# A change to a kernel

A Trainium2 kernel in raw Bass. Each change is traced through the code before it is run; then its result is given, and at the end why.

## The inputs

From the reference program:

~~~python
D_MODEL = 1024
BATCH = 1
SEQ = 512
DEPTH = 2
CHUNK = 64
SC_WIDTH = D_MODEL // 2
SC_KERNEL = 3
GLA_HEADS = 4
GLA_DK = D_MODEL // 2 // GLA_HEADS
GLA_DV = D_MODEL // GLA_HEADS
GLA_RANK = 16
GLA_GATE_NORM = 16.0
CF_KERNEL = 31
MLP_HIDDEN = 4 * D_MODEL
EPS = 1e-6
GLA_KEY = GLA_HEADS * GLA_DK
GLA_VAL = GLA_HEADS * GLA_DV
AB_SPLIT = (SC_WIDTH, SC_WIDTH, SC_WIDTH, GLA_KEY, GLA_KEY, GLA_VAL, GLA_VAL, GLA_RANK)
AB_IN = sum(AB_SPLIT)
AB_MIX = SC_WIDTH + GLA_VAL
kernel_name = "hybrid_shortconv_gla_conformer_trunk"
_drawn_inputs = setup_inputs
def setup_inputs(seed: int = 0) -> dict:
    key = jax.random.key(seed)
    ks = iter(jax.random.split(key, 32))
    ne = (DEPTH + 1) // 2
    no = DEPTH // 2
    D = D_MODEL
    def nrm(shape, scale):
        return jax.random.normal(next(ks), shape, jnp.float32) * scale
    def gain(shape):
        return 1.0 + nrm(shape, 0.02)
    return {
        "x": nrm((BATCH, SEQ, D), 1.0),
        "norm_mix_pre": gain((DEPTH, D)),
        "norm_mix_post": gain((DEPTH, D)),
        "norm_mlp_pre": gain((DEPTH, D)),
        "norm_mlp_post": gain((DEPTH, D)),
        "ab_w_in": nrm((ne, D, AB_IN), D ** -0.5),
        "gla_w_gk2": nrm((ne, GLA_RANK, GLA_KEY), GLA_RANK ** -0.5),
        "gla_b_gk2": nrm((ne, GLA_KEY), 0.01),
        "sc_w_conv": nrm((ne, SC_KERNEL, SC_WIDTH), SC_KERNEL ** -0.5),
        "gla_norm_g": gain((ne, GLA_DV)),
        "ab_w_out": nrm((ne, AB_MIX, D), AB_MIX ** -0.5),
        "cf_w_pw1": nrm((no, D, 2 * D), D ** -0.5),
        "cf_b_pw1": nrm((no, 2 * D), 0.01),
        "cf_w_dw": nrm((no, CF_KERNEL, D), CF_KERNEL ** -0.5),
        "cf_b_dw": nrm((no, D), 0.01),
        "cf_ln_g": gain((no, D)),
        "cf_ln_b": nrm((no, D), 0.01),
        "cf_w_pw2": nrm((no, D, D), D ** -0.5),
        "cf_b_pw2": nrm((no, D), 0.01),
        "mlp_w1": nrm((DEPTH, D, MLP_HIDDEN), D ** -0.5),
        "mlp_w2": nrm((DEPTH, MLP_HIDDEN, D), MLP_HIDDEN ** -0.5),
    }
def setup_inputs(seed=0):
    import zlib
    import numpy as np
    out = dict(_drawn_inputs(seed))
    spreads = {}
    factors = {'norm_mix_post': 2.914,
     'norm_mlp_pre': 3.347,
     'norm_mlp_post': 10.866,
     'gla_b_gk2': 8.0,
     'gla_norm_g': 5.177,
     'cf_b_pw1': 8.0,
     'cf_b_dw': 5.486,
     'cf_ln_g': 24.762,
     'cf_ln_b': 49.831,
     'cf_b_pw2': 35.471}
    for name, (base, spread) in spreads.items():
        noise = np.random.default_rng([zlib.crc32(name.encode()), seed]).standard_normal(out[name].shape)
        drawn = base * np.exp(spread * noise) if base else spread * noise
        out[name] = __import__('jax').numpy.asarray(drawn.astype(out[name].dtype))
    for name, factor in factors.items():
        out[name] = (out[name] * factor).astype(out[name].dtype)
    return out
~~~

## The kernel

This version passes the check below. Parts that the changes do not touch are left out, as marked.

~~~python
from contextlib import ExitStack
import concourse.bass as bass
import numpy as np
from concourse import mybir
P = 128
D = 1024
T = 512
KT = D // P
CHUNK = 64
HEADS = 4
DK = D // 2 // HEADS
DV = D // HEADS
# ... lines 13 to 16 left out
HID = 4 * D
HT = HID // P
EPS = 1e-6
CP = T // P
# ... lines 21 to 24 left out
VEC, _at = {}, 0
for _name, _n in VEC_SIZES:
    VEC[_name] = _at
    _at += _n
NVEC = _at
STAGES = [("in_proj", 36), ("out_proj", 12), ("up0", 32), ("down0", 32), ("pw1", 16), ("pw2", 8),
          ("up1", 32), ("down1", 32)]
FIRST, _at = {}, 0
for _name, _n in STAGES:
    FIRST[_name] = _at
    _at += _n
STEPS = dict(STAGES)
TOTAL_STEPS = _at
RING = 4
AHEAD = 3
def build(nc, x_t, w_in, w_gk2, b_gk2, w_out, w_pw1, w_pw2, w_up, w_down, vecs, squares, masks, out_t):
# ... lines 41 to 43 left out
    with ctx:
        def sb(name, shape, dt=fp32):
            return ctx.enter_context(nc.sbuf_tensor(name, shape, dt))
        def sem(name):
            return ctx.enter_context(nc.semaphore(name))
        x = sb("x", [P, KT, T])
        raw = [sb(f"raw{i}", [P, D]) for i in range(RING)]
        w_hi = [sb(f"w_hi{i}", [P, D], f32r) for i in range(RING)]
        w_lo = [sb(f"w_lo{i}", [P, D], f32r) for i in range(RING)]
        h_hi = sb("h_hi", [P, KT, T], f32r)
        h_lo = sb("h_lo", [P, KT, T], f32r)
        y = sb("y", [P, KT, T])
        vec = sb("vec", [P, NVEC])
        sq_const = sb("sq_const", [P, 3, P])
        mask = sb("mask", [P, LEVELS * CHUNK + P], u8)
# ... lines 59 to 65 stand in the diff
            pass
        m_hl = sb("m_hl", [P, RING, 2, T], f32r)
        with ExitStack() as over:
            def mx(name, shape):
                return over.enter_context(nc.sbuf_tensor(name, shape, fp32))
            y_a = mx("y_a", [P, SCW // P, T])
            o = mx("o", [P, 2 * HEADS, T])
            q = mx("q", [P, HEADS, T])
            k = mx("k", [P, HEADS, T])
            b = mx("b", [P, HEADS, T])
            v = mx("v", [P, CP, HEADS * DV])
        with ExitStack() as over:
            def mx(name, shape):
                return over.enter_context(nc.sbuf_tensor(name, shape, fp32))
# ... lines 80 to 96 left out
        ones = sq_const[:, 0, :]
        ident = sq_const[:, 1, :]
        tri = sq_const[:, 2, :]
        ps = ctx.enter_context(nc.psum_tensor("ps", [P, 8, 512], fp32))
# ... lines 101 to 106 stand in the diff
        s_x = [sem(f"s_x{i}") for i in range(KT)]
        s_x_again = sem("s_x_again")
        s_raw = [sem(f"s_raw{i}") for i in range(RING)]
        s_whi = sem("s_whi")
        s_wlo = sem("s_wlo")
        s_pe = {n: sem(f"s_pe_{n}") for n, _ in STAGES}
        s_free = sem("s_free")
        s_hhi = sem("s_hhi")
        s_hlo = sem("s_hlo")
        s_xsq = sem("s_xsq")
# ... lines 117 to 123 stand in the diff
        s_yn = sem("s_yn")
        s_xnew = sem("s_xnew")
        s_out = sem("s_out")
# ... lines 127 to 165 left out
        def narrow_step_done(step):
            g, j = divmod(step, 4)
            return 7 * g + (j + 1 if j < 3 else 7)
# ... lines 169 to 175 stand in the diff
        ORDER = [n for n, _ in STAGES]
        @block.sync
        def _(sp):
            def narrow_group(w, g0, col, i=None, n=0):
                for j in range(4):
                    step = g0 + j if i is None else None
                    src = w[256 * j:256 * j + 256, bass.ds(col, 512)].rearrange("(a p) n -> p a n", p=P)
                    if i is None:
                        if step >= RING:
                            sp.wait_ge(s_wlo, step - RING + 1)
# ... lines 186 to 192 stand in the diff
            sp.dma_start(sq_const[:, :, :], squares).then_inc(s_const, 16)
            sp.dma_start(mask_in, masks).then_inc(s_const, 16)
            sp.dma_start(w_lr[:, :, :], w_in[:, 4608:4624].rearrange("(a p) n -> p a n", p=P)).then_inc(s_lr_in, 16)
            sp.dma_start(wgk2[0:RANK, :], w_gk2).then_inc(s_gk_in, 16)
            sp.dma_start(wgk2[RANK:RANK + 1, :], b_gk2).then_inc(s_gk_in, 16)
            for g in range(1, 9):
                narrow_group(w_in, 4 * g, cols[g])
            def wide(stage, w, row0, k0, k1):
                base = FIRST[stage]
                with sp.Fori(k0 // 4, k1 // 4) as i:
                    for s in range(4):
                        row = sp.snap(i * 512 + (row0 + s * P))
                        sp.wait_ge(s_wlo, i * 4 + (base + s - RING + 1))
                        sp.dma_start(raw[s][:, :], w[bass.ds(row, P), :]).then_inc(s_raw[s], 16)
            wide("out_proj", w_out, SCW, 0, 8)
            wide("out_proj", w_out, -8 * P, 8, 12)
            sp.wait_ge(s_op, CP)
            sp.dma_start(x[:, :, :], x_t.rearrange("(a p) n -> p a n", p=P)).then_inc(s_x_again, 16)
# ... lines 211 to 220 left out
            for m in range(KT):
                sp.wait_ge(s_xnew, 3 * KT + m + 1)
                sp.dma_start(out_t[m * P:(m + 1) * P, :], x[:, m, :]).then_inc(s_out, 16)
            sp.wait_ge(s_out, 16 * KT)
        @block.gpsimd
        def _(pool):
            with pool.Fori(0, TOTAL_STEPS // RING) as i:
# ... lines 228 to 232 left out
        def _(act):
            def w_high(step):
                s = step % RING
                act.wait_ge(s_raw[s], 16 * (step // RING + 1))
                if step >= RING:
# ... lines 238 to 244 stand in the diff
                nc.scalar.activation(w_hi[s][:, :], raw[s][:, :], ACT.Copy).then_inc(s_whi, 1)
            def m_high(src, kk, ready, slot_free):
                if ready is not None:
                    act.wait_ge(*ready)
# ... lines 249 to 264 stand in the diff
                if m < 3:
                    w_high(m)
# ... lines 267 to 278 stand in the diff
                    act.wait_ge(s_sp, 1)
                    nc.scalar.activation(softp, softp, ACT.Exp, scale=-1.0).then_inc(s_sp, 1)
                    act.wait_ge(s_sp, 2)
                    nc.scalar.activation(softp, softp, ACT.Ln, bias=1.0).then_inc(s_sp, 1)
                if n == 10:
                    act.wait_ge(s_bp, 1)
                    nc.scalar.activation(b[:, :, :], ps[:, 4:8, :], ACT.Copy).then_inc(s_b, 1)
# ... lines 286 to 295 left out
                if n == 22:
                    act.wait_ge(s_kdp, 1)
                    nc.scalar.activation(kd_tok[:, :, :], ps[:, 4:8, :], ACT.Copy).then_inc(s_kd, 1)
                if n in (21, 25):
                    for t in range(4):
                        c = t + (4 if n == 25 else 0)
                        act.wait_ge(s_free, 16 + c + 1)
                        nc.scalar.activation(gate[:, c, :], gate[:, c, :], ACT.Silu).then_inc(s_silu, 1)
                if n in (25, 27, 29, 31):
                    c = (n - 25) // 2
                    act.wait_ge(s_op, c + 1)
                    nc.scalar.activation(o[:, :, c * P:(c + 1) * P],
                                         ps[:, 4:6, :].rearrange("p a (c n) -> p (a c) n", n=P), ACT.Copy).then_inc(s_o, 1)
                if n == 32:
                    act.wait_ge(s_o, CP)
# ... lines 311 to 313 left out
                if n == 34:
                    act.wait_ge(s_oss, 1)
                    nc.scalar.activation(q[:, :, :], ps[:, 4:8, :], ACT.Sqrt, bias=eps, scale=1.0 / DV).then_inc(s_osqrt, 1)
            def wide_stage(stage, tiles, mid0, ready, first=0):
# ... lines 318 to 326 stand in the diff
            def close(stage, o_idx, pre):
                post = 2 * o_idx - 1
# ... lines 329 to 336 stand in the diff
            wide_stage("out_proj", lambda kk: out_tiles[kk], 0,
                       lambda kk: (s_mid, 2) if kk < 8 else (s_mid, 2 + kk - 7))
            close("out_proj", 1, ("mlp_pre", 0))
            def mlp(layer):
                up, down = f"up{layer}", f"down{layer}"
                o_idx = 1 if layer == 0 else 3
                mid_done = 6 if layer == 0 else 6 + HT + KT
# ... lines 344 to 352 stand in the diff
                    for n in range(8):
                        s = (n + AHEAD) % RING
                        act.wait_ge(s_raw[s], i * 32 + 16 * ((u0 + n + AHEAD) // RING + 1))
                        if n == 0:
                            act.wait_ge(s_pe[up], i * 14)
                        else:
                            act.wait_ge(s_pe[up], i * 14 + narrow_step_done(n - 1))
                        nc.scalar.activation(w_hi[s][:, :], raw[s][:, :], ACT.Copy).then_inc(s_whi, 1)
                for kk in range(4):
                    w_high(d0 + kk + AHEAD)
                    m_high(mid[:, kk + 3, :], kk + 3, (s_mid, mid_done + kk + 4), (s_pe[down], kk) if kk else None)
                with act.Fori(1, 7) as i:
                    for c in range(4):
                        s = (c + AHEAD) % RING
                        act.wait_ge(s_raw[s], i * 16 + 16 * ((d0 + c + AHEAD) // RING + 1))
                        act.wait_ge(s_pe[down], i * 4 + c)
                        nc.scalar.activation(w_hi[s][:, :], raw[s][:, :], ACT.Copy).then_inc(s_whi, 1)
                        act.wait_ge(s_mid, i * 4 + (mid_done + c + 4))
# ... lines 371 to 377 stand in the diff
                close(down, o_idx + 1, ("mix_pre", KT) if layer == 0 else None)
# ... lines 379 to 387 stand in the diff
                        act.wait_ge(s_free, FREED["pw1"] + 8 * (c // 4) + t + 1)
                        nc.scalar.activation(sg[:, t, :], sg[:, t, :], ACT.Sigmoid, bias=vcol("b_pw1", KT + c)).then_inc(s_sig, 1)
            for m in range(KT):
# ... lines 391 to 393 left out
                nc.scalar.activation((acc if m == 0 else work[m % 2])[:, :], d[:, m, :], ACT.Square).then_inc(s_lnsq, 1)
            act.wait_ge(s_lnp, 2)
            nc.scalar.activation(rs[:, :], ps[:, 1, :], ACT.Sqrt, bias=eps, scale=1.0 / D).then_inc(s_lnroot, 1)
            def silu_tile(m):
                act.wait_ge(s_z, m + 1)
                nc.scalar.activation(act_d[:, m, :], d[:, m, :], ACT.Silu, bias=vcol("ln_b", m),
                                     scale=vcol("ln_g", m)).then_inc(s_mid, 1)
            mid0 = 6 + HT
            for m in range(3):
                silu_tile(m)
                m_high(act_d[:, m, :], m, (s_mid, mid0 + m + 1), None)
            q0 = FIRST["pw2"]
            for kk in range(KT):
                w_high(q0 + kk + AHEAD)
                if kk + 3 < KT:
                    silu_tile(kk + 3)
                    m_high(act_d[:, kk + 3, :], kk + 3, (s_mid, mid0 + kk + 4), (s_pe["pw2"], kk) if kk else None)
            close("pw2", 3, ("mlp_pre", KT))
            mlp(1)
        @block.tensor
        def _(pe):
            PASSES = ((0, 0), (1, 0), (0, 1))
            def h(kk, part):
# ... lines 417 to 458 stand in the diff
                    last.then_inc(s_lrp, 1)
# ... lines 460 to 466 stand in the diff
                if n == 9:
                    pe.wait_ge(s_g, CP)
                    for hd in range(HEADS):
                        for t in range(CP):
                            last = nc.tensor.matmul(ps[:, 4 + hd, t * P:(t + 1) * P], g_tok[:, t, hd * P:(hd + 1) * P], tri,
                                                    start=True, stop=True)
                    last.then_inc(s_bp, 1)
                if n in (11, 12):
# ... lines 475 to 480 stand in the diff
                                                    q[:, hd, c * P:(c + 1) * P], start=True, stop=True)
                    last.then_inc(s_sc, 1)
                if 14 <= n < 14 + LEVELS:
# ... lines 484 to 486 left out
                    for hd in range(HEADS):
                        for c in range(CP):
                            at = (hd * CP + c) * CHUNK
                            last = nc.tensor.matmul(ps[:, 4 + 2 * (lv % 2) + hd // 2, at % 512:at % 512 + CHUNK],
                                                    k_lv[:, hd, c * P:(c + 1) * P], q_lv[:, at:at + CHUNK],
                                                    start=True, stop=True)
                    last.then_inc(s_sc, 1)
                if n == 21:
                    pe.wait_ge(s_qk, 2 * LEVELS + 2)
                    pe.wait_ge(s_pred, LEVELS + 3)
                    for c in range(CP):
                        for hd in range(HEADS):
                            last = nc.tensor.transpose(ps[:, 4 + c, hd * P:(hd + 1) * P], k[:, hd, c * P:(c + 1) * P], ident)
                    last.then_inc(s_kdp, 1)
                def chunk_update(c):
                    if c == 0:
                        pe.wait_ge(s_kd, 1)
                        pe.wait_ge(s_free, 16)
# ... lines 505 to 507 left out
                    for hd in range(HEADS):
                        at = hd * DV
                        last = nc.tensor.matmul(ps[:, 6 + hd // 2, at % 512:at % 512 + DV], kd_tok[r, c // 2, hd * P:(hd + 1) * P],
                                                v[r, c // 2, at:at + DV], start=True, stop=True)
                    last.then_inc(s_u, 1)
                def outputs(c):
# ... lines 514 to 517 left out
                    pe.wait_ge(s_state, HEADS * (2 * c + 1))
                    for hd in range(HEADS):
                        for w in range(2):
                            at = (2 * hd + w) * P
                            bank, at = 4 + at // 512, at % 512
                            col = hd * DV + w * P
                            for ch in (2 * c, 2 * c + 1):
                                off = (ch % 2) * CHUNK
                                last = nc.tensor.matmul(ps[:, bank, at + off:at + off + CHUNK], v[:, c, col:col + P],
                                                        scores[:, hd * CP + c, off:off + CHUNK], start=True, stop=(ch == 0))
                                if ch:
                                    last = nc.tensor.matmul(ps[:, bank, at + off:at + off + CHUNK], states[:, ch % RING, col:col + P],
                                                            q[:, hd, ch * CHUNK:(ch + 1) * CHUNK], start=False, stop=True)
                    last.then_inc(s_op, 1)
# ... lines 532 to 537 left out
                    outputs(3)
                if n == 33:
                    pe.wait_ge(s_oadd, 1)
# ... lines 541 to 552 stand in the diff
                        pe.wait_ge(s_mlo, mlo0 + k0 + c + 1)
# ... lines 554 to 567 stand in the diff
            f = FREED["out_proj"]
# ... lines 569 to 584 stand in the diff
                                     lambda m: i * 8 + (fu + 4 * half + m + 1))
                mlo0 = 12 if layer == 0 else 12 + HT + KT
                wide_block(down, 0, lambda m: fd + m + 1, mlo0, start=True)
# ... lines 588 to 601 stand in the diff
            pe.wait_ge(s_lnadd, KT - 1)
            pe.wait_ge(s_free, FREED["pw2"] - 6)
            nc.tensor.matmul(ps[:, 1, :], ones, acc[:, :], start=True, stop=True).then_inc(s_lnp, 1)
            f2 = FREED["pw2"] - 8
            m2 = 12 + HT
# ... lines 607 to 613 stand in the diff
            def h_low(m, o_idx, gain):
                dve.wait_ge(s_hhi, KT * o_idx + m + 1)
                nc.vector.scalar_tensor_tensor(h_lo[:, m, :], x[:, m, :], gain, h_hi[:, m, :].bitcast(fp32),
                                               ALU.mult, ALU.subtract).then_inc(s_hlo, 1)
# ... lines 618 to 659 stand in the diff
                    nc.vector.memset(scores, 0.0).then_inc(s_pred, 1)
                if n == 8:
                    for m in range(4):
                        evac("in_proj", 1, m, k[:, m, :], 0)
                    for t in range(CP):
                        dve.wait_ge(s_sp, 3)
                        nc.vector.scalar_tensor_tensor(g_tok[:, t, :], ps[:, 4 + t, :], 0.0, softp[:, t, :],
                                                       ALU.min, ALU.subtract).then_inc(s_g, 1)
                if n in (12, 16):
# ... lines 669 to 675 stand in the diff
                        evac("in_proj", n // 4 - 1, m, gate[:, c, :], 0)
                if n == 28:
                    for m in range(4):
                        evac("in_proj", 6, m, y_a[:, m, :], 0)
                if n == 32:
                    for m in range(4):
                        evac("in_proj", 7, m, work[m % 2][:, :], 0)
                        dve.wait_ge(s_free, 28 + m + 1)
                        nc.vector.tensor_tensor(sc_p[:, m, :], work[m % 2][:, :], y_a[:, m, :], ALU.mult).then_inc(s_scv, 1)
                if n in (12, 13):
# ... lines 686 to 689 left out
                    nc.vector.copy_predicated(scores[:, 8 * half:8 * half + 8, :], dm,
                                              ps[:, 4 + 2 * half:6 + 2 * half, :].rearrange("p a (c i) -> p (a c) i", i=P)).then_inc(s_pred, 1)
# ... lines 692 to 705 left out
                if 0 <= lp < LEVELS:
# ... lines 707 to 710 left out
                    for bank in range(2):
# ... lines 712 to 714 left out
                        last = nc.vector.copy_predicated(dst, mk, src)
# ... lines 716 to 763 left out
                if n == 34:
# ... lines 765 to 770 left out
                    for w in range(2):
                        nc.vector.tensor_tensor(gv[:, :, w, :], gv[:, :, w, :], q[:, :, :], ALU.mult).then_inc(s_ors, 1)
                    for w in range(2):
                        dve.wait_ge(s_ors, 2 + w)
                        nc.vector.scalar_tensor_tensor(ov[:, :, w, :], ov[:, :, w, :], vcol("gla_g", w), gv[:, :, w, :],
                                                       ALU.mult, ALU.mult).then_inc(s_mid, 1)
# ... lines 777 to 782 left out
            for m in range(4):
                evac("in_proj", 8, m, work[m % 2][:, :], 0)
                dve.wait_ge(s_free, 32 + m + 1)
                dve.wait_ge(s_scv, 4 + 3 * m + 3)
                nc.vector.tensor_tensor(y_a[:, m, :], y_a[:, m, :], work[m % 2][:, :], ALU.mult).then_inc(s_mid, 1)
# ... lines 788 to 791 left out
            def close(stage, o_idx, gain, gain0, pre, pre0, bias):
                post = 2 * o_idx - 1
                for m in range(KT):
                    dve.wait_ge(s_pe[stage], wide_bank_done(stage, m))
# ... lines 796 to 807 stand in the diff
                        h_low(m - 1, o_idx, vcol(pre, pre0 + m - 1))
                        if m > 1:
# ... lines 810 to 816 stand in the diff
                mid_done = 6 if layer == 0 else 6 + HT + KT
                mhi0 = 12 if layer == 0 else 12 + HT + KT
                f_up = FREED[up]
                def evac_group(half, i=None, tile0=0):
                    at = (lambda c, per: c) if i is None else (lambda c, per: i * per + c)
                    g0 = tile0 // 4
                    for m in range(4):
                        dve.wait_ge(s_pe[up], at(narrow_bank_done(g0, m), 14))
                        nc.vector.tensor_tensor(work[m % 2][:, :], ps[:, 4 * half + m, :], rs[:, :], ALU.mult).then_inc(s_free, 1)
                        dve.wait_ge(s_free, at(f_up + tile0 + m + 1, 8))
# ... lines 827 to 833 stand in the diff
                    m_low(mid[:, kk, :], kk, mhi0 + kk + 1)
                with dve.Fori(1, 4) as i:
                    evac_group(0, i, 0)
                    evac_group(1, i, 4)
                m_low(mid[:, 3, :], 3, mhi0 + 4)
                with dve.Fori(1, 8) as i:
                    for c in range(4):
                        dve.wait_ge(s_mhi, i * 4 + (mhi0 + c + 1))
                        nc.vector.tensor_tensor(m_hl[:, c, 1, :], mid[:, bass.ds(i * 4 + c, 1), :].rearrange("p a n -> p (a n)"),
                                                m_hl[:, c, 0, :].bitcast(fp32), ALU.subtract).then_inc(s_mlo, 1)
                if layer == 0:
                    close(down, 2, "mlp_post", 0, "mix_pre", KT, None)
                else:
                    close(down, 4, "mlp_post", KT, None, 0, None)
# ... lines 848 to 854 stand in the diff
                for m in range(4):
                    dve.wait_ge(s_pe["pw1"], narrow_bank_done(2 * half, m))
                    nc.vector.tensor_tensor(sg[:, m, :], ps[:, m, :], rs[:, :], ALU.mult).then_inc(s_free, 1)
                for m in range(4):
                    c = 4 * half + m
                    dve.wait_ge(s_pe["pw1"], narrow_bank_done(2 * half + 1, m))
                    nc.vector.tensor_tensor(work[m % 2][:, :], ps[:, 4 + m, :], rs[:, :], ALU.mult).then_inc(s_free, 1)
                    dve.wait_ge(s_free, f + 8 * half + 4 + m + 1)
                    dve.wait_ge(s_sig, c + 1)
                    nc.vector.scalar_tensor_tensor(u[:, c, CF_K - 1:], work[m % 2][:, :], vcol("b_pw1", c), sg[:, m, :],
                                                   ALU.add, ALU.mult).then_inc(s_u1, 1)
# ... lines 866 to 868 left out
                base = 1 + 4 * per * half
                with dve.Fori(0, 4) as i:
# ... lines 871 to 875 left out
                    for n in range(CF_K):
                        if n == 0:
                            nc.vector.tensor_scalar(dt_, ut(0), vec[:, bass.ds(wcol, 1)], vec[:, bass.ds(bcol, 1)],
                                                    ALU.mult, ALU.add).then_inc(s_cv, 1)
# ... lines 880 to 942 left out
~~~

## The check

Each version is built for the chip and then run in the instruction-level simulator with its race detector on. The run must end, and the outputs must be finite and agree with the reference within bounds. A version can fail by a data race, a semaphore race, a deadlock, NaN or inf, wrong values, a read of memory that it has not written, or a refusal by the build. The simulator fills memory that was never written with NaN and refuses most reads of bytes that still belong to an earlier tile.

## Change 1, to the kernel above

~~~diff
--- before.py
+++ after.py
@@ -59,7 +59,7 @@
         acc = sb("acc", [P, T])
         work = [sb(f"work{i}", [P, T]) for i in range(2)]
         rs = sb("rs", [P, T])
-        rs_tok = sb("rs_tok", [P, CP])
+        r_tok = sb("r_tok", [P, CP])
         e_last = sb("e_last", [P, HEADS, T // CHUNK])
         w_lr = sb("w_lr", [P, KT, RANK])
         with nc.sbuf_tensor("gate", [P, 2 * HEADS, T], fp32) as gate:
@@ -101,6 +101,7 @@
         def vcol(name, c):
             return vec[:, VEC[name] + c:VEC[name] + c + 1]
         eps = vcol("eps", 0)
+        s_vec = sem("s_vec")
         s_const = sem("s_const")
         s_lr_in = sem("s_lr_in")
         s_gk_in = sem("s_gk_in")
@@ -117,7 +118,11 @@
         s_acc = sem("s_acc")
         s_ss = sem("s_ss")
         s_sqrt = sem("s_sqrt")
+        s_inv = sem("s_inv")
+        s_diag = sem("s_diag")
+        s_bc = sem("s_bc")
         s_rs = sem("s_rs")
+        s_qn = sem("s_qn")
         s_mid = sem("s_mid")
         s_mhi = sem("s_mhi")
         s_mlo = sem("s_mlo")
@@ -169,7 +174,7 @@
         def narrow_bank_done(g, m):
             return 7 * g + 3 + m + 1
         def wide_bank_done(stage, m):
-            return STEPS[stage] - 1 + m + 1
+            return STEPS[stage] - 2 + m + 1
         FREED = {"in_proj": 0, "out_proj": 36, "up0": 44, "down0": 76, "pw1": 84, "pw2": 100,
                  "up1": 108, "down1": 140}
         WIDE = ("out_proj", "down0", "pw2", "down1")
@@ -186,7 +191,6 @@
                     else:
                         sp.wait_ge(s_wlo, i * n + (g0 + j - RING + 1))
                     sp.dma_start(raw[j][:, :].rearrange("p (a n) -> p a n", a=2), src).then_inc(s_raw[j], 16)
-            sp.dma_start(vec[:, :], vecs).then_inc(s_const, 16)
             sp.dma_start(x[:, 0, :], x_t[0:P, :]).then_inc(s_x[0], 16)
             cols = [1536, 2048, 2560, 3072, 3584, 4096, 0, 1024, 512]
             narrow_group(w_in, 0, cols[0])
@@ -238,7 +242,7 @@
                     free = step - RING
                     stage = [n for n in ORDER if FIRST[n] <= free][-1]
                     local = free - FIRST[stage]
-                    last = local == STEPS[stage] - 1
+                    last = local >= STEPS[stage] - 2
                     done = narrow_step_done(local) if stage not in WIDE else (
                         wide_bank_done(stage, 7) if last else local + 1)
                     act.wait_ge(s_pe[stage], done)
@@ -249,16 +253,17 @@
                 if slot_free is not None:
                     act.wait_ge(*slot_free)
                 nc.scalar.activation(m_hl[:, kk % RING, 0, :], src, ACT.Copy).then_inc(s_mhi, 1)
+            act.dma_start(vec[:, :], vecs).then_inc(s_vec, 16)
             for m in range(1, KT):
                 act.dma_start(x[:, m, :], x_t[m * P:(m + 1) * P, :]).then_inc(s_x[m], 16)
-            act.wait_ge(s_const, 48)
+            act.wait_ge(s_vec, 16)
             def open_tile(m, o_idx, gain, ready):
                 act.wait_ge(*ready)
                 nc.scalar.activation(h_hi[:, m, :], x[:, m, :], ACT.Copy, scale=gain).then_inc(s_hhi, 1)
                 square_tile(m, 2 * o_idx, x)
             def square_tile(m, norm, src):
                 if m >= 3:
-                    act.wait_ge(s_acc, 7 * norm + m - 2)
+                    act.wait_ge(s_acc, 6 * norm + m - 2)
                 dst = acc if m == 0 else work[m % 2]
                 nc.scalar.activation(dst[:, :], src[:, m, :], ACT.Square).then_inc(s_xsq, 1)
             for m in range(KT):
@@ -267,12 +272,16 @@
                 open_tile(m, 0, vcol("mix_pre", m), (s_x[m], 16))
             def root(norm, bank):
                 act.wait_ge(s_ss, norm + 1)
-                nc.scalar.activation(rs[:, :], ps[:, bank, :], ACT.Sqrt, bias=eps, scale=1.0 / D).then_inc(s_sqrt, 1)
+                nc.scalar.activation(r_tok[:, :], ps[:, bank, 0:CP], ACT.Sqrt, bias=eps, scale=1.0 / D).then_inc(s_sqrt, 1)
+            def keep_rs(norm):
+                act.wait_ge(s_bc, norm + 1)
+                nc.scalar.activation(rs[:, :], ps[:, 7, :], ACT.Copy).then_inc(s_rs, 1)
             for n in range(36):
+                if n == 4:
+                    root(0, 6)
                 w_high(n + AHEAD)
-                if n == 4:
-                    root(0, 7)
-                    nc.scalar.activation(rs_tok[:, :], ps[:, 6, 0:CP], ACT.Sqrt, bias=eps, scale=1.0 / D).then_inc(s_sqrt, 1)
+                if n == 5:
+                    keep_rs(0)
                 if n == 7:
                     act.wait_ge(s_gkp, 1)
                     nc.scalar.activation(softp, ps[:, 4:8, :], ACT.Abs).then_inc(s_sp, 1)
@@ -318,9 +327,9 @@
                 base = FIRST[stage]
                 for kk in range(first, 3):
                     m_high(tiles(kk), mid0 + kk, ready(kk), None)
-                n = len_of = STEPS[stage]
+                n = STEPS[stage]
                 for kk in range(n):
-                    if base + kk + AHEAD < TOTAL_STEPS:
+                    if kk < n - 1:
                         w_high(base + kk + AHEAD)
                     if kk + 3 < n:
                         m_high(tiles(kk + 3), mid0 + kk + 3, ready(kk + 3), (s_pe[stage], kk) if kk else None)
@@ -329,8 +338,9 @@
                 for m in range(KT):
                     act.wait_ge(s_free, FREED[stage] + m + 1)
                     square_tile(m, post, y)
-                root(post, 0)
+                root(post, 6)
                 if pre:
+                    w_high(FIRST[stage] + STEPS[stage] - 1 + AHEAD)
                     for m in range(KT):
                         open_tile(m, o_idx, vcol(pre[0], pre[1] + m), (s_xnew, KT * (o_idx - 1) + m + 1))
             out_tiles = [o[:, c, :] for c in range(8)] + [y_a[:, c, :] for c in range(4)]
@@ -344,9 +354,11 @@
                 mhi0 = 12 if layer == 0 else 12 + HT + KT
                 u0, d0 = FIRST[up], FIRST[down]
                 for n in range(8):
+                    if n == 4:
+                        root(2 * o_idx, 7)
                     w_high(u0 + n + AHEAD)
                     if n == 4:
-                        root(2 * o_idx, 7)
+                        keep_rs(2 * o_idx)
                 for kk in range(3):
                     m_high(mid[:, kk, :], kk, (s_mid, mid_done + kk + 1), None)
                 with act.Fori(1, 4) as i:
@@ -371,7 +383,7 @@
                         nc.scalar.activation(m_hl[:, s, 0, :], mid[:, bass.ds(i * 4 + (c + 3), 1), :].rearrange("p a n -> p (a n)"),
                                              ACT.Copy).then_inc(s_mhi, 1)
                 for kk in range(28, 32):
-                    if d0 + kk + AHEAD < TOTAL_STEPS:
+                    if d0 + kk + AHEAD < TOTAL_STEPS and kk < HT - 1:
                         w_high(d0 + kk + AHEAD)
                     if kk + 3 < HT:
                         m_high(mid[:, kk + 3, :], kk + 3, (s_mid, mid_done + kk + 4), (s_pe[down], kk))
@@ -379,9 +391,11 @@
             mlp(0)
             p0 = FIRST["pw1"]
             for n in range(16):
+                if n == 4:
+                    root(4, 7)
                 w_high(p0 + n + AHEAD)
                 if n == 4:
-                    root(4, 7)
+                    keep_rs(4)
                 if n in (5, 13):
                     for t in range(4):
                         c = t + (4 if n == 13 else 0)
@@ -417,42 +431,65 @@
                 return (h_hi, h_lo)[part][:, kk, :]
             def wt(s, part, c, n=P):
                 return (w_hi, w_lo)[part][s][:, c:c + n]
-            def narrow_group(stage, g, bank0, step_of, bank_free, tokens_out=False, after=None, opening=None):
+            def narrow_group(stage, g, bank0, step_of, bank_free, tokens_out=False, after=None, opening=None, norm=None):
+                def product(j, kk, m, passes):
+                    c = (kk % 2) * 512
+                    for n in passes:
+                        wp, hp = PASSES[n]
+                        if tokens_out:
+                            lhs, rhs = h(kk, hp)[:, m * P:(m + 1) * P], wt(j, wp, c, 512)
+                        else:
+                            lhs, rhs = wt(j, wp, c + m * P), h(kk, hp)
+                        last = nc.tensor.matmul(ps[:, bank0 + m, :], lhs, rhs,
+                                                start=(kk == 0 and n == 0), stop=(kk == KT - 1 and n == 2))
+                    return last
                 for j in range(4):
                     pe.wait_ge(s_wlo, step_of(j))
-                    for kk in (2 * j, 2 * j + 1):
-                        if opening is not None:
-                            pe.wait_ge(s_hhi, KT * opening + kk + 1)
-                            pe.wait_ge(s_hlo, KT * opening + kk + 1)
-                        for m in range(4):
+                    pair = (2 * j, 2 * j + 1)
+                    if norm is not None and j == 0:
+                        for kk in pair:
+                            for m in range(3):
+                                if kk == 0 and bank_free(m) is not None:
+                                    pe.wait_ge(s_free, bank_free(m))
+                                product(j, kk, m, (0, 1, 2))
                             if kk == 0:
-                                free = bank_free(m)
-                                if free is not None:
-                                    pe.wait_ge(s_free, free)
-                            c = (kk % 2) * 512
-                            for n, (wp, hp) in enumerate(PASSES):
-                                if tokens_out:
-                                    lhs, rhs = h(kk, hp)[:, m * P:(m + 1) * P], wt(j, wp, c, 512)
-                                else:
-                                    lhs, rhs = wt(j, wp, c + m * P), h(kk, hp)
-                                last = nc.tensor.matmul(ps[:, bank0 + m, :], lhs, rhs,
-                                                        start=(kk == 0 and n == 0), stop=(kk == KT - 1 and n == 2))
-                            if kk == KT - 1:
-                                last.then_inc(s_pe[stage], 1)
+                                broadcast(norm)
+                        pe.wait_ge(s_rs, norm // 2 + 1)
+                        pe.wait_ge(s_free, bank_free(3))
+                        for kk in pair:
+                            last = product(j, kk, 3, (0, 1, 2))
+                        last.then_inc(s_pe[stage], 1)
+                        continue
+                    for kk in pair:
+                        for part in (((0, 1), (2,)) if opening is not None else ((0, 1, 2),)):
+                            if opening is not None:
+                                pe.wait_ge(s_hhi if part[0] == 0 else s_hlo, KT * opening + kk + 1)
+                            for m in range(4):
+                                if kk == 0 and part[0] == 0 and bank_free(m) is not None:
+                                    pe.wait_ge(s_free, bank_free(m))
+                                last = product(j, kk, m, part)
+                                if kk == KT - 1 and part[-1] == 2:
+                                    last.then_inc(s_pe[stage], 1)
                     if j < 3:
                         last.then_inc(s_pe[stage], 1)
                     if after is not None:
                         after(4 * g + j)
-            def feature_sum(norm, bank):
-                pe.wait_ge(s_acc, 7 * (norm + 1))
-                nc.tensor.matmul(ps[:, bank, :], ones, acc[:, :], start=True, stop=True).then_inc(s_ss, 1)
+            def token_sums(norm, bank):
+                pe.wait_ge(s_acc, 6 * (norm + 1))
+                pe.wait_ge(s_xsq, KT * (norm + 1))
+                for t in range(CP):
+                    nc.tensor.matmul(ps[:, bank, t:t + 1], acc[:, t * P:(t + 1) * P], ones[:, 0:1], start=True, stop=False)
+                    last = nc.tensor.matmul(ps[:, bank, t:t + 1], work[1][:, t * P:(t + 1) * P], ones[:, 0:1], start=False, stop=True)
+                last.then_inc(s_ss, 1)
+            def broadcast(norm):
+                pe.wait_ge(s_diag, norm + 1)
+                nc.tensor.matmul(ps[:, 7, :], ones, work[0][:, :], start=True, stop=True).then_inc(s_bc, 1)
             def gla(n):
                 if n == 3:
-                    pe.wait_ge(s_acc, 7)
-                    for t in range(CP):
-                        nc.tensor.matmul(ps[:, 6, t:t + 1], acc[:, t * P:(t + 1) * P], ones[:, 0:1], start=True, stop=True)
-                    nc.tensor.matmul(ps[:, 7, :], ones, acc[:, :], start=True, stop=True).then_inc(s_ss, 1)
+                    pe.wait_ge(s_const, 32)
+                    token_sums(0, 6)
                 if n == 4:
+                    broadcast(0)
                     pe.wait_ge(s_set, 2)
                     for kk in range(KT):
                         last = nc.tensor.matmul(ps[0:RANK, 4, :], w_lr[:, kk, :], x[:, kk, :], start=(kk == 0), stop=(kk == KT - 1))
@@ -460,7 +497,7 @@
                 if n == 6:
                     pe.wait_ge(s_lr, 1)
                     pe.wait_ge(s_gk_in, 32)
-                    pe.wait_ge(s_sqrt, 2)
+                    pe.wait_ge(s_rs, 1)
                     for t in range(CP):
                         last = nc.tensor.matmul(ps[:, 4 + t, :], lr[:, t * P:(t + 1) * P], wgk2, start=True, stop=True)
                     last.then_inc(s_gkp, 1)
@@ -475,6 +512,7 @@
                     half = n - 11
                     pe.wait_ge(s_b, 1)
                     pe.wait_ge(s_free, 8)
+                    pe.wait_ge(s_qn, HEADS)
                     for hd in (2 * half, 2 * half + 1):
                         for c in range(CP):
                             last = nc.tensor.matmul(ps[:, 4 + hd, c * P:(c + 1) * P], k[:, hd, c * P:(c + 1) * P],
@@ -541,12 +579,16 @@
                     for hd in range(HEADS):
                         last = nc.tensor.matmul(ps[:, 4 + hd, :], ones, b[:, hd, :], start=True, stop=True)
                     last.then_inc(s_oss, 1)
-            pe.wait_ge(s_const, 48)
             for g in range(9):
                 narrow_group("in_proj", g, 0, lambda j: 4 * g + j + 1, lambda m: 4 * (g - 1) + m + 1 if g else None,
                              tokens_out=g in (2, 3), after=gla, opening=0 if g == 0 else None)
             def wide_block(stage, k0, banks_free, mlo0, i=None, start=False, stop=False):
                 base = FIRST[stage]
+                def product(c, m):
+                    for n, (wp, hp) in enumerate(PASSES):
+                        last = nc.tensor.matmul(ps[:, m, :], wt(c, wp, m * P), m_hl[:, c, hp, :],
+                                                start=(start and c == 0 and n == 0), stop=(stop and c == 3 and n == 2))
+                    return last
                 for c in range(4):
                     if i is None:
                         pe.wait_ge(s_wlo, base + k0 + c + 1)
@@ -554,14 +596,16 @@
                     else:
                         pe.wait_ge(s_wlo, i * 4 + (base + c + 1))
                         pe.wait_ge(s_mlo, i * 4 + (mlo0 + c + 1))
+                    if stop and c == 2:
+                        continue
                     for m in range(8):
                         if start and c == 0 and banks_free(m) is not None:
                             pe.wait_ge(s_free, banks_free(m))
-                        for n, (wp, hp) in enumerate(PASSES):
-                            last = nc.tensor.matmul(ps[:, m, :], wt(c, wp, m * P), m_hl[:, c, hp, :],
-                                                    start=(start and c == 0 and n == 0), stop=(stop and c == 3 and n == 2))
                         if stop and c == 3:
-                            last.then_inc(s_pe[stage], 1)
+                            product(2, m)
+                            product(3, m).then_inc(s_pe[stage], 1)
+                        else:
+                            last = product(c, m)
                     if not (stop and c == 3):
                         last.then_inc(s_pe[stage], 1)
             pe.wait_ge(s_osqrt, 1)
@@ -569,16 +613,16 @@
             wide_block("out_proj", 0, lambda m: f - 4 + m + 1 if m < 4 else None, 0, start=True)
             wide_block("out_proj", 4, None, 0)
             wide_block("out_proj", 8, None, 0, stop=True)
-            feature_sum(1, 0)
+            token_sums(1, 6)
+            broadcast(1)
             def mlp(layer):
                 up, down = f"up{layer}", f"down{layer}"
                 o_idx = 1 if layer == 0 else 3
                 u0, d0 = FIRST[up], FIRST[down]
                 fu, fd = FREED[up] - 8, FREED[down] - 8
                 narrow_group(up, 0, 0, lambda j: u0 + j + 1, lambda m: fu + m + 1, opening=o_idx)
-                feature_sum(2 * o_idx, 7)
-                pe.wait_ge(s_sqrt, 2 * o_idx + 2)
-                narrow_group(up, 1, 4, lambda j: u0 + 4 + j + 1, lambda m: fu + 4 + m + 1)
+                token_sums(2 * o_idx, 7)
+                narrow_group(up, 1, 4, lambda j: u0 + 4 + j + 1, lambda m: fu + 4 + m + 1, norm=2 * o_idx)
                 with pe.Fori(1, 4) as i:
                     for half in range(2):
                         narrow_group(up, None, 4 * half, lambda j: i * 8 + (u0 + 4 * half + j + 1),
@@ -588,14 +632,15 @@
                 with pe.Fori(1, 7) as i:
                     wide_block(down, 0, None, mlo0, i=i)
                 wide_block(down, 28, None, mlo0, stop=True)
-                feature_sum(2 * o_idx + 1, 0)
+                token_sums(2 * o_idx + 1, 6)
+                broadcast(2 * o_idx + 1)
             mlp(0)
             p0, fp = FIRST["pw1"], FREED["pw1"] - 8
             narrow_group("pw1", 0, 0, lambda j: p0 + j + 1, lambda m: fp + m + 1, opening=2)
-            feature_sum(4, 7)
-            pe.wait_ge(s_sqrt, 6)
+            token_sums(4, 7)
             for g in range(1, 4):
-                narrow_group("pw1", g, 4 * (g % 2), lambda j: p0 + 4 * g + j + 1, lambda m: fp + 4 * g + m + 1)
+                narrow_group("pw1", g, 4 * (g % 2), lambda j: p0 + 4 * g + j + 1, lambda m: fp + 4 * g + m + 1,
+                             norm=4 if g == 1 else None)
             pe.wait_ge(s_cv, 1 + KT * (CF_K + 1))
             pe.wait_ge(s_free, FREED["pw2"] - 7)
             nc.tensor.matmul(ps[:, 0, :], ones, acc[:, :], start=True, stop=True).then_inc(s_lnp, 1)
@@ -607,7 +652,8 @@
             pe.wait_ge(s_lnroot, 1)
             wide_block("pw2", 0, lambda m: f2 + m + 1, m2, start=True)
             wide_block("pw2", 4, None, m2, stop=True)
-            feature_sum(5, 0)
+            token_sums(5, 6)
+            broadcast(5)
             mlp(1)
         @block.vector
         def _(dve):
@@ -618,42 +664,48 @@
             def add_square(m, norm):
                 dve.wait_ge(s_xsq, KT * norm + m + 1)
                 if m > 1:
-                    dve.wait_ge(s_acc, 7 * norm + m - 1)
+                    dve.wait_ge(s_acc, 6 * norm + m - 1)
                 nc.vector.tensor_tensor(acc[:, :], acc[:, :], work[m % 2][:, :], ALU.add).then_inc(s_acc, 1)
-            def inverse_rms(root_no):
-                dve.wait_ge(s_sqrt, root_no)
-                nc.vector.reciprocal(rs[:, :], rs[:, :]).then_inc(s_rs, 1)
-                dve.wait_ge(s_rs, root_no)
-            dve.wait_ge(s_const, 48)
+            def inverse_rms(norm):
+                dve.wait_ge(s_sqrt, norm + 1)
+                nc.vector.reciprocal(r_tok[:, :], r_tok[:, :]).then_inc(s_inv, 1)
+                dve.wait_ge(s_inv, norm + 1)
+                on_diagonals(work[0][:, :], r_tok).then_inc(s_diag, 1)
+            def on_diagonals(out, per_token):
+                return nc.vector.tensor_tensor(out.rearrange("p (t i) -> p t i", i=P),
+                                               ident.rearrange("p (a i) -> p a i", a=1).broadcast_to([P, CP, P]),
+                                               per_token[:, :].rearrange("p (t a) -> p t a", a=1).broadcast_to([P, CP, P]),
+                                               ALU.mult)
+            dve.wait_ge(s_vec, 16)
             for m in range(KT):
                 h_low(m, 0, vcol("mix_pre", m))
-                if m:
+                if 0 < m < KT - 1:
                     add_square(m, 0)
+            dve.wait_ge(s_const, 32)
             nc.vector.tensor_copy(mask[:, :], mask_in)
             nc.vector.memset(lr, 1.0).then_inc(s_set, 1)
             dve.wait_ge(s_lr_in, 16)
-            gains = vec[:, VEC["mix_pre"]:VEC["mix_pre"] + KT]
             for kk in range(KT):
                 last = nc.vector.tensor_scalar(w_lr[:, kk, :], w_lr[:, kk, :], vcol("mix_pre", kk), None, ALU.mult)
             last.then_inc(s_set, 1)
-            def evac(stage, g, m, out, bank0, scale=None, done=None):
-                dve.wait_ge(s_pe[stage], narrow_bank_done(g, m) if done is None else done)
-                if scale is None:
-                    return nc.vector.tensor_tensor(out, ps[:, bank0 + m, :], rs[:, :], ALU.mult).then_inc(s_free, 1)
-                return nc.vector.scalar_tensor_tensor(out, ps[:, bank0 + m, :], scale, rs[:, :],
-                                                      ALU.mult, ALU.mult).then_inc(s_free, 1)
+            def evac(stage, g, m, out, bank0):
+                dve.wait_ge(s_pe[stage], narrow_bank_done(g, m))
+                return nc.vector.tensor_tensor(out, ps[:, bank0 + m, :], rs[:, :], ALU.mult).then_inc(s_free, 1)
             def halves(t, s):
                 return t.rearrange("p (c s) -> p c s", s=s)
             flat = lambda t: t[:, :, :].rearrange("p a n -> p (a n)")
             for n in range(37):
                 if n == 4:
-                    inverse_rms(1)
                     for m in range(4):
-                        evac("in_proj", 0, m, q[:, m, :], 0, scale=float(DK) ** -0.5)
-                    dve.wait_ge(s_sqrt, 2)
-                    nc.vector.reciprocal(rs_tok[:, :], rs_tok[:, :]).then_inc(s_rs, 1)
-                    dve.wait_ge(s_rs, 2)
+                        dve.wait_ge(s_pe["in_proj"], narrow_bank_done(0, m))
+                        nc.vector.tensor_copy(q[:, m, :], ps[:, m, :]).then_inc(s_free, 1)
+                    inverse_rms(0)
                 if n == 5:
+                    dve.wait_ge(s_rs, 1)
+                    dve.wait_ge(s_free, HEADS)
+                    for m in range(4):
+                        nc.vector.scalar_tensor_tensor(q[:, m, :], q[:, m, :], float(DK) ** -0.5, rs[:, :],
+                                                       ALU.mult, ALU.mult).then_inc(s_qn, 1)
                     dve.wait_ge(s_lrp, 1)
                     dve.wait_ge(s_set, 1)
                     nc.vector.tensor_tensor(lr[0:RANK, :], ps[0:RANK, 4, :], rs[0:RANK, :], ALU.mult).then_inc(s_lr, 1)
@@ -669,7 +721,7 @@
                     for m in range(4):
                         c = 512 * (n == 16)
                         dve.wait_ge(s_pe["in_proj"], narrow_bank_done(n // 4 - 1, m))
-                        nc.vector.tensor_scalar(v[:, m, c:c + 512], ps[:, m, :], rs_tok[:, m:m + 1], None, ALU.mult).then_inc(s_free, 1)
+                        nc.vector.tensor_scalar(v[:, m, c:c + 512], ps[:, m, :], r_tok[:, m:m + 1], None, ALU.mult).then_inc(s_free, 1)
                 if n in (20, 24):
                     for m in range(4):
                         c = m + 4 * (n == 24)
@@ -796,12 +848,12 @@
                     nc.vector.tensor_scalar(y[:, m, :], ps[:, m, :], vcol(bias, m) if bias else 0.0, None, ALU.add).then_inc(s_free, 1)
                     if m >= 2:
                         add_square(m - 1, post)
-                add_square(KT - 1, post)
-                inverse_rms(post + 2)
+                inverse_rms(post)
                 if o_idx == 1:
                     dve.wait_ge(s_x_again, 16)
+                dve.wait_ge(s_bc, post + 1)
                 for m in range(KT):
-                    nc.vector.scalar_tensor_tensor(y[:, m, :], y[:, m, :], vcol(gain, gain0 + m), rs[:, :], ALU.mult, ALU.mult).then_inc(s_yn, 1)
+                    nc.vector.scalar_tensor_tensor(y[:, m, :], y[:, m, :], vcol(gain, gain0 + m), ps[:, 7, :], ALU.mult, ALU.mult).then_inc(s_yn, 1)
                     dve.wait_ge(s_yn, KT * (o_idx - 1) + m + 1)
                     nc.vector.tensor_tensor(x[:, m, :], x[:, m, :], y[:, m, :], ALU.add).then_inc(s_xnew, 1)
                     if pre and m:
@@ -810,7 +862,6 @@
                             add_square(m - 1, 2 * o_idx)
                 if pre:
                     h_low(KT - 1, o_idx, vcol(pre, pre0 + KT - 1))
-                    add_square(KT - 1, 2 * o_idx)
             def mlp(layer):
                 up, down = f"up{layer}", f"down{layer}"
                 o_idx = 1 if layer == 0 else 3
@@ -827,7 +878,8 @@
                         dst = mid[:, tile0 + m, :] if i is None else mid[:, bass.ds(i * 8 + (tile0 + m), 1), :].rearrange("p a n -> p (a n)")
                         nc.vector.scalar_tensor_tensor(dst, work[m % 2][:, :], 0.0, work[m % 2][:, :],
                                                        ALU.max, ALU.mult).then_inc(s_mid, 1)
-                inverse_rms(2 * o_idx + 2)
+                inverse_rms(2 * o_idx)
+                dve.wait_ge(s_rs, o_idx + 1)
                 evac_group(0)
                 evac_group(1, tile0=4)
                 for kk in range(3):
@@ -848,7 +900,8 @@
             close("out_proj", 1, "mix_post", 0, "mlp_pre", 0, None)
             mlp(0)
             nc.vector.memset(u[:, :, 0:CF_K - 1], 0.0).then_inc(s_uw, 1)
-            inverse_rms(6)
+            inverse_rms(4)
+            dve.wait_ge(s_rs, 3)
             nc.vector.memset(acc[:, :], 0.0).then_inc(s_cv, 1)
             f = FREED["pw1"]
             for half in range(2):
~~~

### Trace

1. Hunks in order.
- `rs_tok` becomes `r_tok`, same [P, CP] shape.
- New semaphores: `s_vec`, `s_inv`, `s_diag`, `s_bc`, `s_qn`.
- `wide_bank_done` uses STEPS-2.
- The `vec` load moves from sync to the scalar queue.
- `w_high` uses `local >= STEPS[stage] - 2`.
- ACT waits on `s_vec`, and `square_tile` counts 6 adds per norm.
- `root` writes `r_tok` from four columns of bank 6 or 7. `keep_rs` copies bank 7 to `rs`.
- in_proj: root at n 4, keep at n 5.
- `wide_stage` drops the last `w_high`, and `close` gains one under `if pre`. `root(post, 6)` replaces bank 0.
- mlp and pw1 ACT loops: root comes before `w_high`, keep after it. The down tail guards `kk < HT - 1`.
- PE: `narrow_group` gains `norm` and split passes. `token_sums` and `broadcast` replace `feature_sum`, and the last two wide steps merge.
- DVE: diagonal build into `work[0]`, q copied then scaled, `close` reads bank 7, and one add fewer per norm.

2. Setup order. `act.dma_start(vec...)` increments `s_vec`; ACT and DVE both wait for 16. `s_const` now gets 32 from squares and masks. DVE waits 32 before `mask_in` and `ident`. PE waits 32 in `gla(3)` before `ones`. Each new reader has a producer.

3. Norm 0 sums. ACT squares m=0 to `acc` and the others to `work[m % 2]`. DVE adds m=1..6, giving `s_acc` 6. Square 7 stays in `work[1]`, and `token_sums` waits `s_acc` 6 and `s_xsq` 8, then adds both sources per column. Could start=True for column 1 destroy column 0? The Trainium skill's PSUM page says that it clears bits over the bank and not data, and column 0 is already complete at that point. The sum survives.

4. Broadcast algebra. `work[0][p, t*128+i] = ident[p,i] * r_tok[p,t]`. Ones transposed times this gives `r_tok[i,t]` on every partition. `work[0]` held square 6, whose add completed before `s_ss`, `s_sqrt` and then the diagonal write. The matmul waits `s_diag`. The DVE read-after-write on `r_tok` has `s_inv`.

5. Deadlock around in_proj n=4. ACT passes `w_high(6)` with narrow_step_done(2)=3, then root waits for `s_ss` 1 from `gla(3)`. PE step 4 needs `s_free` 1..4, which the q copies give before `inverse_rms`. PE increments `s_pe` to 8 before `gla(4)`. ACT n=5 `w_high(8)` needs exactly 8, then `keep_rs` needs `s_bc` 1. DVE n=5 waits `s_rs` 1 and `s_free` 4, and scores wait `s_qn` 4. The chain has no cycle.

6. Up group 1 with norm=2. Token sums go to bank 7; could DVE still be reading bank 7 from broadcast(1)? The sums need `s_acc` 18. The last add is in iteration m=7 of `close`, after the wait on that iteration's `s_yn`, so all eight reads of bank 7 are finished. Root reads bank 7, then `s_sqrt` and `s_diag` precede the broadcast. The bank 7 products come after `s_rs` 2, so `keep_rs` has finished. ACT's `w_high(u0+7)` needs 7 from group 0, which is complete. Counts of `s_rs` are 1, 2, 3, 4 for norms 0, 2, 4, 6, matching `o_idx + 1` and `norm // 2 + 1`.

7. Post norms. Bank 6 is written after `s_xsq` 8*(norm+1), and each square waits for its `s_free`, so all eight banks are evacuated. The y multiply reads one SBUF and one PSUM tensor, which is legal. `work[0]` is rewritten by square 2 of the pre norm after `s_xnew`, and that follows `s_bc`.

8. Merged wide steps. out_proj: c=2 is skipped, then `product(2, m)` and `product(3, m)` run per bank. Increments: 10 from steps 0..9, then 8, total 18 = wide_bank_done(7). Step 10's slot waits 18. `m_hl` step kk+3 waits `s_pe` kk, at most n-4, so the slots hold.

9. The moved `w_high` needs to be matched over all four stages. The helper `close` now executes `w_high(FIRST[stage] + STEPS[stage] - 1 + AHEAD)` whenever `pre` is set.
- out_proj: `wide_stage` stops at kk=10, i.e. step 36+10+3=49. close gives 50, then up0 begins with `w_high(u0 + 0 + 3)`=51. Contiguous.
- down0: FIRST 80, the guard stops at kk=30 (step 113). close gives 114, then pw1 begins at 112+3=115. Contiguous.
- down1: `pre` is None. The guard with TOTAL_STEPS leaves nothing past step 199.
- pw2: FIRST = 36+12+32+32+16 = 128. Its own ACT loop is printed and no hunk touches it: `for kk in range(KT): w_high(q0 + kk + AHEAD)`. kk=7 does step 138. Then `close("pw2", 3, ("mlp_pre", KT))` has `pre` set and does 128+8-1+3 = 138 again. mlp(1) starts at 136+3 = 139. Step 138 is therefore converted twice.

10. Does anything make the second conversion harmless? Step 138 uses slot 2. Its waits are `s_raw[2]` >= 16*35 = 560 and `s_pe["pw2"]` >= 6+8 = 14. Both were already met at the first conversion. The first one raises `s_whi` to 139, and Pool's low part of step 138 follows (its body is left out, but `s_wlo` is what sync and PE count). Sync's refill for step 142 into `raw[2]` waits `s_wlo` >= 142-4+1 = 139, so the DMA may start as soon as that low part is done. The second conversion comes after eight squares and `root(5, 6)`, and reads `raw[2]` with only the old wait for 560. Nothing orders it before or after the DMA write of step 142. The second write of `w_hi[2]` likewise has no wait on Pool's read of `w_hi[2]`. PE has not consumed step 138 by then, since up1 waits for `s_hhi`.

11. Consequences. `raw[2]` probably already holds step 142, so `w_hi[2]` gets rows of the wrong step while `w_lo[2]` belongs to 138; the values would be wrong too. The extra increment makes `s_whi` one ahead: at step 139 it reads 141 rather than 140. Pool's gate for the next step can then pass before ACT has written that step's high part, a further unordered pair. No wait is starved by a surplus count, so a hang is not expected.

12. Remaining places. q scaling waits `s_free` 4 before reading q. `r_tok` stays intact until root(1), so the v evacuations at n 12 and 16 read norm 0. `rs` is not overwritten in `close`; its next writer comes after the in_proj evacuations through `s_free` waits. No second fault is found.

13. Weighing. The norm rewrite is consistent in counts and banks. The one fault is the doubled step 138 in pw2, unavoidable in the instruction stream. The first thing to be met should be an unordered access on `raw[2]` (DMA write of step 142 against the ACT read) or on `w_hi[2]`; wrong values would follow only if the detector stayed silent. The forecast is a data race.

Verdict before the run: it fails with a data race (chance of passing: 4 in 100).

### Result

The version failed with a data race.

~~~text
RaceCondition: Single-core race (core 0)
READ(raw2) without proper synchronization with prior op WRITE(raw2) that updates s_raw2 to 576, but this READ only waited on s_raw2 >= 560. The prior op is SDMA packets on HWDGE queue of SP (qSPDynamicHW) engines 0,1,2,3,4,5,6,7,8,9,10,11,12,13,14,15 (#149 on engine 0).
Prior Instruction I-397 :  SP DMACopy out=[dt.float32@raw2_set:[[1024, 128], [512, 2], [1, 512]], R64[SP_bcreg0_lo:SP_bcreg0_hi]] in=[dt.float32@w_up_set:R[SP_tmp_395][[4096, 128], [524288, 2], [1, 512]], R64[SP_bcreg0_lo:SP_bcreg0_hi]] queue=qSPDynamicHW mode=Copy oob_is_err=True cce_op=AluOpType.bypass single_packet=False ant_dge_precooked=True  update:S[s_raw2]+=16
Current Instruction I-1276 : ACT Activation wait:S[s_pe_pw2]>=14 out=[dt.float32r@w_hi2_set:[[1024, 128], [1, 1024]]] in=[dt.float32@raw2_set:[[1024, 128], [1, 1024]], 0, 1, 0] func=ActivationFunctionType.Copy  update:S[s_whi]++1
~~~

## Trying a fix

Steps 9 and 10 found this fault: I-1276 is the second `w_high` of step 138, in `close`, with its waits for 560 and `s_pe_pw2` 14, while I-397 is step 142's refill, raising `s_raw2` to 576. The pw2 loop must stop before its last conversion.

~~~diff
--- before.py
+++ after.py
@@ -419,5 +419,6 @@
             q0 = FIRST["pw2"]
             for kk in range(KT):
-                w_high(q0 + kk + AHEAD)
+                if kk < KT - 1:
+                    w_high(q0 + kk + AHEAD)
                 if kk + 3 < KT:
                     silu_tile(kk + 3)
~~~

The pw2 loop now ends at step 137, `close` converts 138 once, and `mlp(1)` begins at 139, so `s_whi` counts each step once and step 142's refill waits for the only conversion. The later wait cannot starve pw2, whose last step is 135. The remaining risk lies in layer 1, which the race may have hidden, but it repeats layer 0's counts; a pass is likely. Chance of passing: 91 in 100.

The patched version passed the check.

The run confirms that ending the pw2 loop at step 137 removes the race and that no second fault shows in the simulator; the patched version was not run on a chip. The patch cures the fault: step 138 is converted once, by `close`. It gives up only that step's conversion ahead of `close`, as the change does at `out_proj` and `down0`. That step 142's refill waits for this conversion rests on Pool waiting for `s_whi` before its low part, in lines that are left out. Among the printed loops no other place repeats a step.

## Why change 1 failed

A ring slot may be read only between the wait for its fill and the signal that frees it, so a second conversion after that signal is not covered by the first one's waits. `s_whi` also counts one conversion per step. Before the change the stage loops called `w_high`, and `close` never did. The wait of sync on `s_wlo` then held each refill until the step's single conversion and its low part were over.

The rule is the message's own, and the Trainium skill's architecture overview says that engines synchronise only through semaphores. A chip would be exposed too: `w_hi[2]` can receive step 142's weights while step 138 is still to be multiplied.

The trace in hindsight. The forecast was right. Step 9 decided it, by matching the moved call at each stage and finding 138 twice; steps 9 and 10 hold when recounted.

The result settles the `raw[2]` half of step 13's doubt. The `w_hi[2]` write against Pool's read, and step 11's early Pool gate, rest on Pool's left-out body and stay likely, not run. The patched version passes with the rest of the norm rewrite unchanged, which agrees with step 12 as far as the simulator checks.

To carry over. When a prefetch call moves from several stage loops into a shared helper, list the step numbers each caller issues, including callers whose loops the change leaves alone. A repeated step reads a ring slot under a wait that is already met, which is a race once the slot may have been freed for its refill, and it adds a surplus increment to the count.
